# A change to a kernel

A Trainium2 kernel in Tile. Each change is traced through the code before it is run; then its result is given, and at the end why.

## The inputs

From the reference program:

~~~python
D_MODEL = 2048
BATCH = 1
SEQ = 512
DEPTH = 1
HEAD_DIM = 128
N_HEADS = D_MODEL // HEAD_DIM
N_HEADS_A = N_HEADS // 2
N_HEADS_B = N_HEADS - N_HEADS_A
WIDTH_A = N_HEADS_A * HEAD_DIM
WIDTH_B = N_HEADS_B * HEAD_DIM
DIL_CONFIGS = ((128, 1), (512, 4), (2048, 16))
DIL_BLOCK = 128
NSA_KV_GROUPS = 2
NSA_HPG = N_HEADS_B // NSA_KV_GROUPS
KV_WIDTH_B = NSA_KV_GROUPS * HEAD_DIM
CMP_BLOCK = 32
CMP_STRIDE = 16
CMP_HIDDEN = 2 * HEAD_DIM
SEL_BLOCK = 64
SEL_TOP_N = 16
SEL_FORCED_LOCAL = 2
SEL_Q_CHUNK = 64
FORCE_BONUS = 1.0e3
WIN_SIZE = 512
WIN_BLOCK = 128
N_GATES = 3
FFN_HIDDEN = -(-(8 * D_MODEL) // (3 * 256)) * 256
RMS_EPS = 1e-6
NEG_INF = -1e30
COL_SIZES = (WIDTH_A, WIDTH_A, WIDTH_A,
             WIDTH_B,
             KV_WIDTH_B, KV_WIDTH_B,
             KV_WIDTH_B, KV_WIDTH_B,
             KV_WIDTH_B, KV_WIDTH_B,
             N_HEADS_B * N_GATES)
P_IN = sum(COL_SIZES)
kernel_name = "hybrid_dilated_nsa_swiglu_block"
def setup_inputs(seed: int = 0) -> dict:
    key = jax.random.key(seed)
    ks = jax.random.split(key, 20)
    f32 = jnp.float32
    nrm = lambda k, shape, fan_in: jax.random.normal(k, shape, f32) * (fan_in ** -0.5)
    gain = lambda k, shape: 1.0 + 0.02 * jax.random.normal(k, shape, f32)
    return {
        "x": jax.random.normal(ks[0], (BATCH, SEQ, D_MODEL), f32),
        "norm1_g": gain(ks[1], (DEPTH, D_MODEL)),
        "w_in": nrm(ks[2], (DEPTH, D_MODEL, P_IN), D_MODEL),
        "cmp_pe_k": 0.1 * jax.random.normal(ks[3], (DEPTH, CMP_BLOCK, HEAD_DIM), f32),
        "cmp_w1_k": nrm(ks[4], (DEPTH, CMP_BLOCK * HEAD_DIM, CMP_HIDDEN), CMP_BLOCK * HEAD_DIM),
        "cmp_w2_k": nrm(ks[5], (DEPTH, CMP_HIDDEN, HEAD_DIM), CMP_HIDDEN),
        "cmp_pe_v": 0.1 * jax.random.normal(ks[6], (DEPTH, CMP_BLOCK, HEAD_DIM), f32),
        "cmp_w1_v": nrm(ks[7], (DEPTH, CMP_BLOCK * HEAD_DIM, CMP_HIDDEN), CMP_BLOCK * HEAD_DIM),
        "cmp_w2_v": nrm(ks[8], (DEPTH, CMP_HIDDEN, HEAD_DIM), CMP_HIDDEN),
        "grp_norm_a": gain(ks[9], (DEPTH, WIDTH_A)),
        "grp_norm_b": gain(ks[10], (DEPTH, WIDTH_B)),
        "w_out": nrm(ks[11], (DEPTH, WIDTH_A + WIDTH_B, D_MODEL), WIDTH_A + WIDTH_B),
        "norm2_g": gain(ks[12], (DEPTH, D_MODEL)),
        "w_gate": nrm(ks[13], (DEPTH, D_MODEL, FFN_HIDDEN), D_MODEL),
        "w_up": nrm(ks[14], (DEPTH, D_MODEL, FFN_HIDDEN), D_MODEL),
        "w_down": nrm(ks[15], (DEPTH, FFN_HIDDEN, D_MODEL), FFN_HIDDEN),
        "final_g": gain(ks[16], (D_MODEL,)),
    }
def setup_inputs(seed=0):
    import zlib
    import numpy as np
    out = dict(_drawn_inputs(seed))
    spreads = {}
    factors = {'norm1_g': 2.71,
     'cmp_pe_k': 8.0,
     'grp_norm_a': 15.389,
     'grp_norm_b': 15.802,
     'norm2_g': 5.2,
     'final_g': 8.433,
     'cmp_pe_v': 3.109}
    for name, (base, spread) in spreads.items():
        noise = np.random.default_rng([zlib.crc32(name.encode()), seed]).standard_normal(out[name].shape)
        drawn = base * np.exp(spread * noise) if base else spread * noise
        out[name] = __import__('jax').numpy.asarray(drawn.astype(out[name].dtype))
    for name, factor in factors.items():
        out[name] = (out[name] * factor).astype(out[name].dtype)
    return out
~~~

## The kernel

This version passes the check below. Parts that the changes do not touch are left out, as marked.

~~~python
import math
from collections import deque
from contextlib import ExitStack
import numpy as np
import concourse.bass as bass
import concourse.tile as tile
from concourse import mybir
from concourse._compat import with_exitstack
F32 = mybir.dt.float32
F32R = mybir.dt.float32r
AF = mybir.ActivationFunctionType
OP = mybir.AluOpType
S = 512
# ... lines 14 to 16 left out
NH = 8
# ... lines 18 to 36 left out
M = 7
MC = 128 * M
def pair_units(x, y, i):
    return [("pair", x, y, i, n) for n in range(4)]
def plan():
# ... lines 42 to 44 left out
        for half in range(2):
# ... lines 46 to 56 left out
    for half in (1, 0):
        p += [("out", nb, half) for nb in (range(KB) if half else PASS2)]
# ... lines 59 to 63 left out
IN_OFF = {"ks": OFF_KS, "kw": OFF_KW, "vs": OFF_VS, "vw": OFF_VW, "qb": OFF_QB, "qa": OFF_QA,
          "ka": OFF_KA, "va": OFF_VA}
@with_exitstack
def block_kernel(ctx: ExitStack, tc: tile.TileContext, xt, wst, wdn, smalls, wg, w2c, bias, ident_in, out):
# ... lines 68 to 70 left out
    pe, act, dve, pool_e, sp = nc.tensor, nc.scalar, nc.vector, nc.gpsimd, nc.sync
    base = ctx.enter_context(tc.tile_pool(name="base", bufs=1))
    wp = ctx.enter_context(tc.tile_pool(name="wp", bufs=1))
    ps = ctx.enter_context(tc.tile_pool(name="ps", bufs=1, space=bass.MemoryType.PSUM))
    mem = ctx.enter_context(tc.tile_pool(name="mem", bufs=1, space=bass.MemoryType.DRAM))
    kept_o = [mem.tile([128, S], F32, name=f"o{i}") for i in range(KB)]
    kept_hs = [mem.tile([128, S], F32, name=f"res{nb}") for nb in range(KB)]
    kept_acc = mem.tile([128, 2, S], F32, name="squares")
# ... lines 79 to 88 left out
    slot = {x: base.tile([128, KB * S + 64], F32R, name="a" + x) for x in "hl"}
    ah = slot["h"][:, MH:MH + KB * S].rearrange("p (a b) -> p a b", b=S)
    al = slot["l"][:, ML:ML + KB * S].rearrange("p (a b) -> p a b", b=S)
# ... lines 92 to 94 left out
    warm = ps.tile([128, 512], F32, tag="misc", name="warm")
    for _ in range(12):
# ... lines 97 to 100 left out
    RB = 5
    def load_to(n):
        while state["dma"] < min(n, len(units)):
            u = state["dma"]
            t = wp.tile([128, 1024], F32, tag="raw", name="raw", bufs=RB)
            for k in range(2 if u < TWO else 1):
                c = slice(512 * k, 512 * k + 512) if u < TWO else slice(0, 1024)
                sp.dma_start(t[:, c], wst[u][:, c])
# ... lines 109 to 117 stand in the diff
    lag = deque()
    def wsplit(even):
        return both(wp, 512, MH if even else WH, tag="w", name="w", bufs=5)
    class Job:
# ... lines 122 to 124 left out
        def first(self):
# ... lines 126 to 130 left out
            for h, l, src, sign in self.parts():
                act.activation(h, src, AF.Copy, scale=sign)
        def parts(self):
            at = 0
            for src, sign in self.src() if self.pieces else [(self.src(), 1.0)]:
                c = slice(at, at + src.shape[-1])
                at = c.stop
                yield self.h[:, c], self.l[:, c], src, sign
        def second(self):
            for h, l, src, sign in self.parts():
                if sign < 0:
# ... lines 142 to 146 left out
    class Twin:
# ... lines 148 to 153 left out
        def first(self):
# ... lines 155 to 166 left out
    PAIR = ("P1", "P5", "P2", "P6", "X", "P7", "P3", "Y", "P4")
# ... lines 168 to 227 left out
    pos = {"half": 0}
# ... lines 229 to 240 left out
    def later(n, f):
        i = len(lag)
        while i and lag[i - 1][0] > pos["half"] + n:
            i -= 1
        lag.insert(i, (pos["half"] + n, f))
# ... lines 246 to 279 left out
    class Spread:
        def __init__(self, col):
            self.col, self.n = col, col.shape[-1]
        def __call__(self, copy=True, tag="misc", bufs=1, room=False):
            pb = ps.tile([128, 512], F32, tag=tag, name="prb", bufs=bufs)
            for t in range(self.n):
                pe.matmul(pb[:, 128 * t:128 * t + 128], self.col[:, t:t + 1].to_broadcast([128, 128]), ident,
# ... lines 287 to 289 left out
            if not copy:
                return pb
            act.activation(self.r[:, :128 * self.n], pb[:, :128 * self.n], AF.Copy)
# ... lines 293 to 295 left out
    def split_act(i, src, gain, n=0):
# ... lines 297 to 300 left out
        if n:
            later(n, low)
# ... lines 303 to 305 left out
    ap_ = attn.enter_context(tc.tile_pool(name="attn", bufs=1))
    AREAS = {"T2": (32, 0), "T3": (0, 0), "T4": (0, 32)}
    def area(tag, dtype=F32R):
        front, behind = AREAS[tag]
        n = 2 * M * 256
        return ap_.tile([128, front + n + behind], dtype, tag=tag, name=tag)[:, front:front + n]
    early = {n: area(n, d) for n, d in (("T2", F32R), ("T3", F32), ("T4", F32))}
    osb = {}
    gates = ap_.tile([128, 4, 32], F32, name="gates")[:, :, :24]
    kc = sm[:, SM_PK:SM_PK + 64]
    cmp_ = ExitStack()
    cp = cmp_.enter_context(tc.tile_pool(name="cmp", bufs=1))
    kvs = cp.tile([128, 2, 2, 16, 2, 2, 32], F32R, name="kvs")
    wgs = early["T2"][:, :KB * 48].rearrange("p (a i b) -> p a i b", i=2, b=24)
    xsq, wgt = early["T3"][:, :S], early["T3"][:, S:S + KB * 24].rearrange("p (a b) -> p a b", b=24)
    w2 = base.tile([128, S], F32, tag="r", name="w2", bufs=2).rearrange("p (a b) -> p a b", a=4)
    hids = {0: cp.tile([128, 256], F32, name="hids")}
    hidt = {0: cp.tile([128, 2, 1, 64], F32, name="hidt")}
    LO, HI = slice(0, 256), slice(256, 512)
# ... lines 325 to 342 stand in the diff
        if k:
            dve.tensor_tensor(xsq, xsq, t, op=OP.add)
    for k in range(KB):
        x = xc.pop(k)
        split_act(k, x, sm[:, SM_G1 + k:SM_G1 + k + 1])
        later(0 if k < KB - 1 else -1, lambda k=k, x=x: square(k, x))
# ... lines 349 to 354 left out
        run_unit([(pc[n], ah[:, k, :], al[:, k, :], k == 0, k == KB - 1) for n in range(4)])
# ... lines 356 to 358 left out
    split_to(pos["half"] + 4)
    r1 = Rsqrt(tokens(xsq), D)
    pg = ps.tile([128, 512], F32, tag="o", name="pg")
# ... lines 362 to 368 left out
    def kv_low():
        if pend:
            l, u, h = pend.pop()
# ... lines 372 to 378 stand in the diff
        tv = kv_src[0].rearrange("p (i c) -> p i c", i=16)
        c = (SM_PK, SM_PV)[s] + 16 * v
        u = cp.tile([128, S], F32, tag="ku", name="ku", bufs=3)
        uv = u.rearrange("p (i c) -> p i c", i=16)
        n = 32 - v
        if v:
            pool_e.memset(uv[:, :, 31:], 0.0)
# ... lines 386 to 389 left out
        pend.append((l, uv, h))
    kv_src = [None]
    for s in range(2):
        for g in range(2):
            for v in range(2):
                tasks.append(lambda s=s, g=g, v=v: kv_part(s, g, v))
# ... lines 396 to 398 left out
    raw = []
    def mix_load(i):
# ... lines 401 to 404 left out
        if i in (4, 6):
            t = late["pool"].tile([128, 2 * S + 64], F32, tag="qb" if i == 4 else "qa", name="mxy")
            x, y = t[:, :S], t[:, S:2 * S]
        else:
            x, y = (late["pool"].tile([128, S], F32, tag="e3", name="mx") if p is late else
                    ap_.tile([128, S], F32, tag="slots", name="mx") if p is ap_ else
                    cp.tile([128, S], F32, tag="ku", name="mx", bufs=3)
                    for p in ((ap_, late) if i == 5 else (ap_, cp) if i % 2 else (cp, cp)))
        mix_in[i] = x, y
        pool_e.dma_start(x, xt[i])
        pool_e.dma_start(y, xt[M + i])
    def raw_load():
        for n, tag in enumerate(("ka", "va")):
            t = late["pool"].tile([128, 2 * S + 64], F32, tag=tag, name="raw1")[:, :2 * S]
            raw.append(t.rearrange("p (i h c) -> p i h c", h=2, c=256))
            for i in range(2):
                pool_e.dma_start(t[:, S * i:S * i + S], xt[2 * n + i])
# ... lines 422 to 475 left out
            if hooks[0] > 1:
                mixes.popleft()()
# ... lines 478 to 484 stand in the diff
        t = gated[0]
        p = ps.tile([128, 4, 128], F32, tag="misc", name="pgt")
# ... lines 487 to 492 left out
    def w1_unit(n):
        s, i = divmod(n, 8)
        if n == 0:
            hid[0] = ps.tile([128, 512], F32, tag="t", name="phid", bufs=2)
            hid[1] = ps.tile([128, 512], F32, tag="t", name="phid", bufs=2)
        p = hid[s]
        for k in range(2):
            h, l = next_half()
            for a in range(2):
# ... lines 502 to 504 left out
                pe.matmul(p[:, :256], kvs[:, s, v, r, :, :, :], wh, start=(q == 0), stop=False, skip_group_check=True)
                pe.matmul(p[:64, :256], kvs[:, s, v, r, 0, :, :], wl, start=False, stop=(q == 31),
# ... lines 507 to 513 stand in the diff
        for hb in range(2):
            for i in range(2):
                pe.matmul(pt[:, 64 * hb:64 * hb + 64], hids[s][:, 128 * hb:128 * hb + 128],
                          ident[:, 64 * i:64 * i + 64], start=(i == 0), stop=(i == 1))
        if s:
            hidt[1] = late["pool"].tile([128, 384], F32, tag="e1", name="hidt").rearrange(
# ... lines 520 to 530 left out
        p2 = ps.tile([128, 512], F32, tag="misc", name="pcmp")
# ... lines 532 to 545 left out
    def in_unit(p, half, between=0):
        subs = [(p, ah[:, 8 * half + k, :], al[:, 8 * half + k, :], half == 0 and k == 0,
                 half == 1 and k == 7) for k in range(8)]
# ... lines 549 to 552 left out
    def compression(n):
        for _ in range(n):
# ... lines 555 to 558 left out
    def kvq(tag):
        return ap_ if tag[1] in "sw" else late["pool"]
    def pair_unit(x, y, at=None):
        a, b = proj_block(), proj_block()
        dve.memset(b[:, HI], 0.0)
        place_of = {"P1": (a, LO), "P2": (a, LO), "P3": (a, HI),
                    "P6": (b, LO), "P7": (b, LO), "P4": (b, LO), "P5": (b, HI)}
        operand = {"P1": "B11", "P2": "B21", "P3": "B22", "P4": "T4", "P5": "T1", "P6": "T2", "P7": "T3"}
        s = ap_.tile([128, 2, 256], F32, tag="slots", name="slots")
        def add(o, p, q):
            dve.tensor_tensor(o, p, q, op=OP.add)
        for name in PAIR:
# ... lines 571 to 581 left out
            for part in (range(4), range(4, M)):
                h, l = next_half()
                now_in[0] = 1
                for n, k in enumerate(part):
                    w = slice(128 * n, 128 * n + 128)
                    mm(p[:, c], h[:, w], l[:, w], th[:, k, :], tl[:, k, :], name == "P1" and k == 0,
                       name in ("P3", "P4") and k == M - 1)
                if part.stop < M:
                    side_hook[0](1)
            if name == "P1":
# ... lines 592 to 595 left out
            elif name == "P6":
                add(s[:, 0, :], s[:, 1, :], b[:, LO])
            elif name == "P7":
                add(b[:, HI], s[:, 1, :], b[:, LO])
            elif name == "P3":
                add(a[:, HI], a[:, HI], s[:, 0, :])
                x(a)
            elif name == "P4":
                now_in[0] = 0
                y(b)
            if at:
                at(name)
            if name != "P4":
# ... lines 609 to 615 stand in the diff
            dve.scalar_tensor_tensor(t, p, scale, r1, op0=OP.mult, op1=OP.mult)
        if tag == "ks":
            kv["all"] = ap_.tile([128, KALL], F32R, tag="kall", name="kall")
        if tag in ("ks", "kw"):
            h, l = (kv["all"][:, at:at + S] for at in K_AT[tag])
        else:
            h, l = both(kvq(tag), S, MH if tag[0] == "k" else WH, tag=tag, name=tag)
        def parts():
            act.activation(h, t, AF.Copy)
            dve.tensor_tensor(l, t, h.bitcast(F32), op=OP.subtract)
            if tag == "kw":
                fh, fl = (kv["all"][:, at:at + 128] for at in K_FRONT)
                act.activation(fh, t[:, :128], AF.Copy)
                dve.tensor_tensor(fl, t[:, :128], fh.bitcast(F32), op=OP.subtract)
        if side_hook[0] is step:
            cur["after"].append(parts)
# ... lines 632 to 639 stand in the diff
        p = ps.tile([128, 512], F32, tag="misc", name="pv")
        for b in range(4):
            pe.transpose(p[:, 128 * b:128 * b + 128], t[:, 128 * b:128 * b + 128], ident)
        h, l = both(kvq(tag), S, WH, tag=tag, name=tag)
        act.activation(h, p, AF.Copy)
# ... lines 645 to 654 stand in the diff
            self.gate, self.o, self.first, self.last, self.done = gate, o, first, last, done
            self.e = {}
            self.rows = []
            self.begin = now[0] + {"sel": 2, "dil": 3.5}.get(kind, 1.5)
            self.s_steps = ([lambda: self.s([3])] + [lambda t=t: self.joint(t) for t in (2, 1, 0)] if kind == "sel" else
                            [lambda: self.s([3]), lambda: self.s([2]),
                             lambda: self.s([1, 0] if kind == "dil" else [1])])
            self.t_steps = [self.cmp_t, self.cmp_pv] if kind == "cmp" else [
                lambda: self.t([3]), lambda: (self.t([2]), self.t([1, 0])), self.pv]
        def scaled(self, rows, tiles=(), n=0):
# ... lines 665 to 669 left out
            self.rows.append(f)
            later(now_in[0] + n, f)
# ... lines 672 to 679 left out
        def room(self, t):
            n = (512, 384, 384)[3 - t]
            e = late["pool"].tile([128, n], F32, tag=f"e{t}", name="e")
# ... lines 683 to 685 left out
                    self.e[u] = e[:, o:o + 128 * (u + 1)]
                o += 128 * (u + 1)
        def soft(self, todo, then=None):
# ... lines 689 to 698 stand in the diff
                for a, p, t, (m, den) in todo:
                    et = a.e[:, t, :8 * t + 7] if a.kind == "cmp" else a.e[t]
                    act.activation(et, et, AF.Exp, bias=m, scale=-1.0, accum_out=den)
                own = {}
                for a, p, t, (m, den) in todo:
                    if a.kind != "cmp":
                        own.setdefault(a, []).append((t, rows(a, t, den)))
                for a, fs in own.items():
                    a.scaled(lambda fs=fs: [f() for _, f in fs], [t for t, _ in fs])
                if then:
                    then()
            cur["after"].append(exps)
        def stats(self):
            st = late["pool"].tile([128, 4], F32, tag="st", name="st", bufs=4)
            return [(st[:, 2 * c:2 * c + 1], st[:, 2 * c + 1:2 * c + 2]) for c in range(2)]
        def s(self, tiles):
            p = ps.tile([128, 512], F32, tag="sc", name="psc", bufs=2)
# ... lines 716 to 720 left out
            for t, st in zip(tiles, self.stats()):
# ... lines 722 to 724 left out
                todo.append((self, p[:, o:o + 128 * (t + 1)], t, st))
                o += n
            self.soft(todo)
        def joint(self, t):
            p = ps.tile([128, 512], F32, tag="sc", name="psc", bufs=2)
            c, w = self.cmp, self.win
# ... lines 731 to 736 left out
            if t == 2:
                c.e = late["pool"].tile([128, 4, 32], F32, tag="ec", name="ec")
                c.st = late["pool"].tile([128, 8], F32, tag="stc", name="stc", bufs=2)
# ... lines 740 to 743 left out
            if t == 1:
                pe.matmul(p[:, n:n + 32], q[:, 384:], c.k, start=True, stop=True)
                todo.append((c, p[:, n:n + 32], 3, cst[3]))
            if t == 0:
                if "e0" not in late:
                    late["e0"] = late["pool"].tile([128, 128], F32, name="e0")
# ... lines 750 to 843 left out
    def waiting():
        return any(a.kind != "cmp" for _, a in cur["ready"])
    def advance():
        for _ in range(2):
            turn = cur["turn"]
            cur["turn"] ^= 1
            if turn == 0:
                if cur["t"] is None and cur["ready"] and now[0] - cur["ready"][0][0] >= (4 if cur["ready"][0][1].kind == "cmp" else 3):
# ... lines 852 to 855 left out
                if a is not None:
# ... lines 857 to 859 left out
                    if is_pv and (now[0] - cur["tat"] < (2 if a.kind == "cmp" else 2.5) or (a.v is not None and not a.v.ready())):
# ... lines 861 to 870 left out
            else:
# ... lines 872 to 881 left out
                if a is not None:
                    t = cur["t"]
                    if t is not None and t.kind != "cmp" and a.kind != "cmp" and cur["ti"] <= min(cur["si"], 1):
                        continue
                    a.s_steps[cur["si"]]()
                    cur["si"] += 1
# ... lines 888 to 893 stand in the diff
        return False
    def idle():
        return not queue and not cur["after"] and cur["s"] is None and cur["t"] is None and not cur["ready"]
# ... lines 897 to 905 left out
    def head_done(i, grp):
        def f(p):
            if "oh" not in late:
                late["oh"] = base.tile([128, S], F32, tag="r", name="oh", bufs=2)
            osb[i] = o = back(7) if i == 7 else late["oh"]
# ... lines 911 to 917 stand in the diff
                later(0, lambda: dve.tensor_tensor(a, a, t, op=OP.add))
            else:
                how = {} if first_acc[grp] else {"accum_op": OP.add}
# ... lines 921 to 928 stand in the diff
        split_act(i, osb[8 + i], sm[:, SM_GB + i:SM_GB + i + 1], int(2 < i < 7))
    def last_pair(name):
        if name == "P6":
# ... lines 932 to 934 left out
            for i, n in enumerate((2, 3, 4, 5, 6, 6, 7)):
                later(n, lambda i=i: second_group(i))
            rest["own"] = lambda: second_group(7)
        elif name == "P7":
# ... lines 939 to 941 left out
        elif name == "P4":
# ... lines 943 to 945 left out
    def kv_in(name, sign=None):
        def f(p):
            if name[0] == "k":
# ... lines 949 to 958 stand in the diff
            return
        for name in ("ks", "kw", "vs", "vw"):
            p = proj_block()
            for half in range(2):
                if name == "kw" and half:
# ... lines 964 to 970 left out
                in_unit(p, half, W1_AFTER[name][half][0])
                if w1:
                    if name == "ks" and half == 0:
                        gates_out()
                    n = W1_AFTER[name][half][1]
# ... lines 976 to 982 left out
    late["pool"] = attn.enter_context(tc.tile_pool(name="attn2", bufs=1))
    et_h, et_l = (t.rearrange("p (a b) -> p a b", b=128) for t in both(late["pool"], 13 * 128, MH, name="et"))
    late["e3"] = late["pool"].tile([128, 4, 3, 32], F32, name="ecs")
    dve.memset(late["e3"], 0.0)
    dve.memset(et_h[:, 11, :].bitcast(F32), 0.0)
    dve.memset(et_l[:, 11, :].bitcast(F32), 0.0)
    for _ in range(2):
        queue.appendleft(Turn(lambda: next(comp[1], None)))
    side_hook[0] = step
    for j in range(NH):
# ... lines 993 to 1000 stand in the diff
            if j % 4 == 0:
                kh, kl = (kv["all"][:, at + 128:at + 160] for at in K_FRONT)
                act.activation(kh, kc[:, 32 * g:32 * g + 32], AF.Copy)
                dve.tensor_tensor(kl, kc[:, 32 * g:32 * g + 32], kh.bitcast(F32), op=OP.subtract)
            sel = Att("sel", q, kv["ks"], kv["vs"], bb, 3 * j + 1, o, True, False)
            sel.cmp = Att("cmp", q, kc[:, 32 * g:32 * g + 32], V(et_h[:96, 7 + 3 * g, :]), bb, 3 * j, o, False, False)
            sel.win = Att("win", q, kv["kw"], kv["vw"], bb, 3 * j + 2, o, False, True, head_done(8 + j, 1))
# ... lines 1008 to 1010 left out
            queue.append(sel)
            queue.append(sel.win)
        def take_ka(p):
            k = evac(p, "ka")
# ... lines 1015 to 1021 stand in the diff
        if j:
            pair_unit(take_qb, lambda p: took.update(q=evac(p, "qa", -SCALE)))
        else:
# ... lines 1025 to 1030 left out
            for n, f in ((1, lambda: raw_scale(0)), (2, lambda: raw_diff(0)), (2, lambda: mix_step(4, SCALE_X)),
                         (3, lambda: mix_step(4, SUMS)), (3, lambda: raw_scale(1)), (4, lambda: mix_step(4, HIGHS)),
                         (4, lambda: raw_diff(1)), (4, lambda: first_term(0, 2, 0)), (5, lambda: mix_step(4, LOWS)),
                         (5, lambda: mix_step(5, SCALE_X)), (5, lambda: first_term(2, 2, 0)),
                         (5, lambda: first_term(0, 2, 1)), (6, lambda: mix_step(5, SUMS)),
                         (6, lambda: mix_step(6, SCALE_X)), (7, lambda: mix_step(5, HIGHS)),
                         (7, lambda: mix_step(6, SUMS)), (7, lambda: first_term(2, 2, 1)),
                         (8, lambda: mix_step(6, HIGHS)), (8, lambda: mix_step(6, LOWS)),
                         (8, lambda: took.update(q=evac(first_q["qa"], "qa", SCALE))),
                         (9, lambda: mix_step(5, LOWS)), (9, lambda: first_term(4, 2, 0)),
                         (9, lambda: first_term(6, 1, 0)), (10, lambda: first_term(4, 2, 1)),
                         (10, lambda: first_term(6, 1, 1))):
                later(n, f)
            first_q = {x: proj_block() for x in ("qb", "qa")}
            for half in range(2):
                for x in ("qb", "qa"):
                    in_unit(first_q[x], half)
                    if half and x == "qb":
                        take_qb(first_q[x])
        pair_unit(take_ka, take_va, last_pair if end else None)
    cur["gap"] = 0.5
    fin = []
    def load_fin(n):
        while len(fin) < min(n, KB // 2):
            k = 2 * len(fin)
            fin.append(wp.tile([128, 1024], F32, tag="raw", name="fin", bufs=RB))
            sp.dma_start(fin[-1].rearrange("p (n c) -> p n c", n=2), wdn[NPH - 1, k:k + 2].rearrange("n p c -> p n c"))
    ORDER0 = ("P1", "P5", "P2", "P7", "P4", "P6", "P3")
    ORDER = ("P1", "P4", "P6", "P5", "P7", "P2", "P3")
    ORDER1 = ("P1", "P4", "P2", "P6", "P5", "P7", "P3")
    def order(f):
        return ORDER0 if not f else ORDER1 if f in (1, 5, 9, 13, 17) or 4 < f <= FB - PH and f % PH in (3, 0) else ORDER
    def quad_jobs(f, names):
# ... lines 1064 to 1068 left out
        def fetch(o, i, k):
            return lambda: pool_e.dma_start(o(), wst[u + i][:, 512 * k:512 * k + 512], accum_op=OP.add)
# ... lines 1071 to 1073 left out
        for k in range(2):
            A11, A21, A22, A12 = (lambda i=i, k=k: q(i, k) for i in range(4))
            if f == 0:
                r["P1", k] = Job(A11, load=None if k else nxt(-1), post=fetch(A11, 1, k))
                r["P5", k] = Job(A21, post=fetch(A21, 0, k))
                r["P7", k] = Job(A11)
                r["P2", k] = Job(A12)
                r["P4", k] = Job(A22, prep=comb(A12, A21))
                r["P6", k] = Job(A21)
                r["P3", k] = Job(A12)
            elif order(f) == ORDER1 and f % PH in (3, 0):
                r["P1", k] = Job(A11)
                r["P4", k] = Job(A22, post=comb(A21, A22))
                r["P6", k] = Job(A22, prep=lambda a=A11, b=A21, o=A22: dve.tensor_tensor(o(), a(), b(), op=OP.add),
                                 post=fetch(A11, 1, k))
                r["P5", k] = Job(A21)
                r["P7", k] = Job(A11)
                r["P2", k] = Job(A12)
                r["P3", k] = Job(A12, prep=comb(A12, A22))
            else:
                r["P1", k] = Job(A11, post=comb(A11, A21))
                r["P4", k] = Job(A22, post=comb(A21, A22))
                r["P6", k] = Job(A22, prep=comb(A22, A11))
                r["P5", k] = Job(A21)
                r["P7", k] = Job(A11)
                r["P2", k] = Job(A12)
                r["P3", k] = Job(A12, prep=comb(A12, A22))
# ... lines 1101 to 1107 left out
        else:
            r["P7", 1].post = lambda: load_fin(RB - 2)
            r["P3", 1].post = lambda: load_fin(RB)
        r["P1", 0].even = f in (0, 2) or f % 2 == 1 or f % PH == 0 and f > 0
# ... lines 1112 to 1119 left out
    DTIME = {"P1": 0, "P2": 3, "P6": 4, "P5": 6, "P7": 8, "P3": 9, "P4": 12}
    second = {}
    def quarter(p, k, name):
# ... lines 1123 to 1132 left out
        return {"P1": (lambda: q(0), None, sums13), "P2": (lambda: q(3), None, None),
                "P6": (lambda: second[k], sum2, None), "P5": (lambda: q(1), None, None),
                "P7": (lambda: q(0), None, None), "P3": (lambda: q(3), sum4, None),
                "P4": (lambda: q(2), None, lambda: load_to(u + RB + 1))}[name]
    def downs(p, items, even=False):
        sched.append(("s", p, items))
        jobs.append(Twin([quarter(p, k, name) for k, name in items], even))
    st = {}
    sched = []
    for f in range(FB):
        qj = quad_jobs(f, order(f))
        p = f // PH - 1
        for i, name in enumerate(order(f)):
            seq = sorted(((k, n) for k in range(8) for n in DTIME), key=lambda x: 7 * x[0] + DTIME[x[1]])
            if name == "P3" and f and f % PH == 0:
                downs(p, seq[:1], True)
            sched.append(("q", f, name))
            jobs += qj[2 * i:2 * i + 2]
            if name == "P3" and f and f % PH == 0:
                for n in range(1, len(seq) - 1, 2):
                    downs(p, seq[n:n + 2], n == 19)
            if name == "P1" and f > PH and f % PH == 1:
                downs(p, seq[-1:])
    for nb in range(KB):
        jobs.append(Job(lambda nb=nb: fin[nb // 2][:, 512 * (nb % 2):512 * (nb % 2) + 512], dst=kept(nb),
# ... lines 1158 to 1164 stand in the diff
    def close_attention():
        side_hook[0] = lambda: None
        def norms():
            r = rest["r"] = Rsqrt(tokens(places[-2]) + tokens(places[-1]), NH * HD)
# ... lines 1169 to 1176 left out
        def close():
# ... lines 1178 to 1185 left out
            for tag in ("ft", "early"):
                for _ in range(2):
                    ffn.tile([128, S], F32, tag=tag, name=tag, bufs=2)
            rest["hsp"] = ExitStack()
            rest["hs"] = rest["hsp"].enter_context(tc.tile_pool(name="hsp", bufs=1)).tile([128, KB, S], F32, name="hs")
            for nb in range(KB):
                sp.dma_start(rest["hs"][:, nb, :], xt[nb])
            for nb, p in pab:
                later(nb // 2, lambda nb=nb, p=p: add_b(nb, p))
        for i in range(8):
            later(i // 2, lambda i=i: split_act(8 + i, osb[i], sm[:, SM_GA + i:SM_GA + i + 1]))
        for n, f in zip(CLOSE, (norms, turn_a, turn_q, close)):
            later(n, f)
# ... lines 1199 to 1204 left out
        dve.tensor_tensor(h, h, rest["a"], op=OP.mult)
        dve.tensor_tensor(p, p, rest["q"], op=OP.mult)
        dve.tensor_tensor(h, h, p, op=OP.add)
# ... lines 1208 to 1214 stand in the diff
        for n in range(2):
            if not s:
                sets.append(next_half())
            if s == 3 and not n:
# ... lines 1219 to 1221 left out
                third = ps.tile([128, 512], F32, tag="sc", name="pab", bufs=2)
                run_unit([(third, ah[:, k, :], al[:, k, :], k == 0, False) for k in range(4)])
            h, l = sets[n]
            mm3(first[n], h[:, 128 * s:128 * s + 128], l[:, 128 * s:128 * s + 128], ah[:, 4 + s, :], al[:, 4 + s, :],
                False, s == 3)
        side_hook[0]()
    pab.extend(enumerate(first))
    for nb in range(2, KB):
# ... lines 1230 to 1234 left out
        else:
            p = out_unit(1, ("proj", "sc", "t")[nb // 2 % 3])
        if "hs" in rest:
            later(0, lambda nb=nb, p=p: add_b(nb, p))
        else:
            pab.append((nb, p))
# ... lines 1241 to 1243 left out
    def ft(name="ft"):
        return ffn.tile([128, S], F32, tag="ft", name=name, bufs=2)
    def early():
        return ffn.tile([128, S], F32, tag="early", name="early", bufs=2)
# ... lines 1248 to 1258 left out
    def terms(nb):
        h, k, n = hs[:, nb, :], hs[:, nb % 8, :], nb % 8
        g, gk = gain2(nb), gain2(nb % 8)
        sq = ps.tile([128, S], F32, tag="sc", name="sq", bufs=2)
        t = ps.tile([128, S], F32, tag="t", name="tm", bufs=2)
# ... lines 1264 to 1301 left out
    for i in range(KB):
        nb = PASS2[i]
        p = out_unit(0)
        later(0, lambda nb=nb, p=p: dve.tensor_tensor(hs[:, nb, :], hs[:, nb, :], p, op=OP.add))
        for i, f in enumerate(terms(nb)):
            later(i + 1, f)
    for n in range(8):
# ... lines 1309 to 1316 stand in the diff
    RESIDUAL = {f: 2 * i for i, f in enumerate((5, 6, 9, 10, 13, 14, 17, 18))}
    def product(f, name):
        key = {"P2": "P1", "P3": "P6" if f else "P3"}.get(name, name)
        if key == name:
            st[key] = banks[name]
# ... lines 1322 to 1334 left out
    def soon(n, f):
        ticks["due"].append((ticks["n"] + n, f))
# ... lines 1337 to 1339 left out
    def down7(p, k, name, wh, wl):
        if not roles:
            seed = ps.tile([128, 512], F32, tag="misc", name="pd")
            pe.matmul(seed[:, :256], ident, sm[:, :1].to_broadcast([128, 256]), start=True, stop=True)
            roles.append((banks["P3"], banks["P4"], seed, ps.tile([128, 512], F32, tag="t", name="pd", bufs=2)))
            roles.append((banks["P1"], banks["P5"], banks["P7"], banks["P6"]))
        b1, b2, b3, b4 = (b[:, :256] for b in roles[k % 2])
        o = {"P1": b1, "P2": b1, "P6": b2, "P3": b2, "P7": b3, "P4": b3, "P5": b4}[name]
        th, tl = parts[name]
        for i in range(2):
            c = slice(128 * i, 128 * i + 128)
            mm(o, wh[:, c], wl[:, c], th[:, i, :], tl[:, i, :], i == 0 and name in ("P1", "P5"), i == 1)
# ... lines 1352 to 1355 left out
        def add(x, q, n):
            how = {"accum_op": OP.add} if p else {}
            return lambda s=sums[x]: pool_e.dma_start(kept_sums[k][:, q:q + n, :], s, **how)
        if name == "P1":
            copy(b2, b1)()
        elif name == "P6":
# ... lines 1362 to 1417 left out
    def finish(f, g, u, c):
# ... lines 1419 to 1424 left out
        if wait:
            later(wait - 1, silu)
# ... lines 1427 to 1439 left out
    held = {}
# ... lines 1441 to 1464 left out
            dve.tensor_tensor(g[:, LO], x("P1"), st["r2"][:, LO], op=OP.mult)
# ... lines 1466 to 1511 left out
    for kind, a, b in sched:
# ... lines 1513 to 1523 left out
        if (f, name) in AWAY:
            first, n, at = AWAY[f, name]
# ... lines 1526 to 1537 left out
        if f and name in ("P1", "P6"):
            o = {"P1": "P6", "P6": "P7"}[name]
            st[o] = banks[o]
            act.activation(st[o][:, :256], st[name][:, :256], AF.Copy)
        if f == 0:
            if name == "P7":
# ... lines 1544 to 1546 left out
                later(1, lambda r=r: st.update(inv=Spread(r.z), r2=Spread(r.y)))
            if name == "P6":
# ... lines 1549 to 1553 left out
                later(5, lambda: act.activation(inv, pinv, AF.Copy))
                st["u"] = early()
            if name in ("P1", "P6", "P3"):
                later(0 if name == "P1" else 1, lambda name=name: after(0, name))
        elif name in ("P1", "P6", "P7", "P2", "P3"):
            later({(FB - 1, "P2"): 0, (FB - 1, "P3"): 3}.get((f, name), 1), lambda f=f, name=name: after(f, name))
    def last():
# ... lines 1561 to 1576 left out
        def square(nb, th):
# ... lines 1578 to 1581 left out
            else:
                t = sqt[:, (LO, HI)[nb % 2]]
                act.activation(t, h, AF.Square)
                if nb < KB - 1:
                    (dve if nb > 12 else pool_e).tensor_tensor(sacc[:, c], sacc[:, c], t, op=OP.add)
            act.activation(h, h, AF.Copy, scale=sm[:, SM_GF + nb:SM_GF + nb + 1])
        r = None
# ... lines 1589 to 1595 stand in the diff
                for i in range(PH):
                    mm3(p[:, :256], wh[:, 128 * i:128 * i + 128], wl[:, 128 * i:128 * i + 128],
                        ah[:, 12 + i, c], al[:, 12 + i, c], i == 0, i == PH - 1)
# ... lines 1599 to 1601 left out
                for _ in range((1, 0, 2)[(2, 4).index(nb) + 1 if th and nb in (2, 4) else 0]):
# ... lines 1603 to 1608 left out
                sq.append((nb, th))
# ... lines 1610 to 1624 left out
def _constants():
# ... lines 1626 to 1631 left out
    bias = np.zeros((16, 128, 512), np.float32)
    for j in range(8):
        sa, sb = slopes[2 * j], slopes[2 * j + 1]
        bias[j] = np.where(mult > 0, sa * r - logm, BIG)
        bias[8 + j] = np.where(r >= 0, sb * r, BIG)
    return ident, bias
def _layout(a):
# ... lines 1639 to 1644 left out
    wst = np.empty((len(units), 128, 1024), np.float32)
# ... lines 1646 to 1670 left out
        wst[i] = b.reshape(128, 1024)
# ... lines 1672 to 1682 left out
    ident, bias = _constants()
    return {"xt": xt, "wst": wst, "wdn": wdn, "smalls": sm, "wg": wg, "w2c": w2, "bias": bias, "ident_in": ident}
_OUT = (2, 128, KB, 256)
def kernel(**inputs):
# ... lines 1687 to 1692 left out
    for name, a in laid.items():
        arrays[f"in_{name}_dram"] = a
        args.append(nc.dram_tensor(f"in_{name}_dram", a.shape, mybir.dt.from_np(a.dtype),
                                   kind="ExternalInput").ap())
    args.append(nc.dram_tensor("out_0_dram", _OUT, F32, kind="ExternalOutput").ap())
# ... lines 1698 to 1703 left out
~~~

## The check

Each version is built for the chip and then run in the instruction-level simulator with its race detector on. The run must end, and the outputs must be finite and agree with the reference within bounds. A version can fail by a data race, a semaphore race, a deadlock, NaN or inf, wrong values, a read of memory that it has not written, or a refusal by the build. The simulator fills memory that was never written with NaN and refuses most reads of bytes that still belong to an earlier tile. Tile gives a tile its slot at its first write; tiles of one tag take their slots in the order in which the code first writes them, while other ready work may be reordered; a deadlock over slots is found when the kernel is built.

## Change 1, to the kernel above

~~~diff
--- before.py
+++ after.py
@@ -109,9 +109,13 @@
             raws[u] = t
             state["dma"] += 1
             if units[u][0] == "pair" and units[u][4] == 0:
-                pool_e.dma_start(t[:, :MC], wst[u + 3][:, :MC], accum_op=OP.add)
+                later(5 if pos["half"] else 0, lambda t=t, u=u: pool_e.dma_start(t[:, :MC], wst[u + 3][:, :MC], accum_op=OP.add))
             if units[u] == ("quad", 0, 1):
                 pool_e.dma_start(t, wst[u + 1], accum_op=OP.add)
+    banked = [0]
+    def proj_block(name="pp"):
+        banked[0] ^= 1
+        return ps.tile([128, 512], F32, tag="pa" if banked[0] else "pb", name=name)
     late = {}
     jobs = []
     todo_b = deque()
@@ -325,18 +329,18 @@
     mixed = {}
     for n, b, c in (("B11", 0, LO), ("T1", 0, HI), ("B21", M, LO), ("B22", M, HI)):
         mixed[n] = tuple(a[:, b:b + M, c] for a in (ah, al))
-    def tmp(name="tmp"):
-        return ap_.tile([128, S], F32, tag="tmp", name=name, bufs=3)
+    def tmp(n, name="tmp"):
+        return ap_.tile([128, S], F32, tag=f"tmp{n}", name=name)
     act.dma_start(sm, smalls)
     xc = {}
     def load_x(k):
-        t = tmp("xc")
+        t = tmp(k % 3, "xc")
         sp.dma_start(t, xt[k])
         xc[k] = t
     load_x(0)
     load_to(1)
     load_x(1)
-    pc = [ps.tile([128, 512], F32, tag=t, name="pc", bufs=2) for t in ("proj", "proj", "sc", "sc")]
+    pc = [proj_block(), proj_block()] + [ps.tile([128, 512], F32, tag="sc", name="pc", bufs=2) for _ in range(2)]
     def square(k, x):
         t = xsq if k == 0 else cp.tile([128, S], F32, tag="ku", name="xsq", bufs=3)
         act.activation(t, x, AF.Square)
@@ -372,7 +376,7 @@
             dve.tensor_tensor(l, u, h.bitcast(F32), op=OP.subtract)
     def kv_part(s, g, v):
         if not v:
-            kv_src[0] = tmp()
+            kv_src[0] = tmp(1 + g)
             dve.tensor_tensor(kv_src[0].rearrange("p (i c) -> p c i", i=16),
                               pc[2 * s + g].rearrange("p (c i) -> p c i", i=16),
                               r1.rearrange("p (c i) -> p c i", i=16), op=OP.mult)
@@ -478,7 +482,7 @@
     side_hook[0] = task
     gated = []
     def gates_in():
-        gated.append(tmp())
+        gated.append(tmp(0))
         dve.tensor_tensor(gated[0][:48, :], pg[:48, :], r1[:48, :], op=OP.mult)
     tasks.insert(2, gates_in)
     def gates_out():
@@ -507,7 +511,7 @@
                           skip_group_check=True)
         if i == 7:
             if s:
-                hids[1] = tmp("hids")[:, :256]
+                hids[1] = tmp(1, "hids")[:, :256]
             act.activation(hids[s], p[:, :256], AF.Copy)
     def compressed(s):
         pt = ps.tile([128, 512], F32, tag="misc", name="phidt")
@@ -609,7 +613,7 @@
                 side_hook[0](0.25 * (M - 4))
     now_in = [0]
     def evac(p, tag, scale=None, keep=False):
-        t = tmp()
+        t = tmp(0 if tag in ("qb", "ks") else 1)
         if scale is None:
             dve.tensor_tensor(t, p, r1, op=OP.mult)
         else:
@@ -632,8 +636,8 @@
         else:
             parts()
         return (h, l, t) if keep else (h, l)
-    def evac_v(p, sign=1.0):
-        t = tmp()
+    def evac_v(p, n, sign=1.0):
+        t = tmp(n)
         dve.scalar_tensor_tensor(t, p, sign, r1, op0=OP.mult, op1=OP.mult)
         return t
     def v_turn(t, tag):
@@ -645,10 +649,11 @@
         dve.tensor_tensor(l, p, h.bitcast(F32), op=OP.subtract)
         return (h, l)
     SCALE = -1.0 / math.sqrt(HD)
+    biases = {}
     def load_bias(i):
-        b = late["pool"].tile([128, 512], F32, tag="bias", name="bias", bufs=2)
+        b = late["pool"].tile([128, 512], F32, tag=f"bias{i // 8}", name="bias")
         sp.dma_start(b, bias[i])
-        return b
+        biases[i] = b
     class Att:
         def __init__(self, kind, q, k, v, bias_t, gate, o, first, last, done=None):
             self.kind, self.q, self.k, self.v, self.bias = kind, q, k, v, bias_t
@@ -689,10 +694,10 @@
             for a, p, t, st in todo:
                 if a.kind == "cmp":
                     n = 8 * t + 7
-                    dve.tensor_tensor_reduce(a.e[:, t, :n], p[:, :n], a.bias[:, 415 - 128 * t:512:16], 1.0, 1e29,
+                    dve.tensor_tensor_reduce(a.e[:, t, :n], p[:, :n], biases[a.bias][:, 415 - 128 * t:512:16], 1.0, 1e29,
                                              OP.add, OP.min, st[0])
                 else:
-                    dve.tensor_tensor_reduce(a.e[t], p, a.bias[:, 384 - 128 * t:512], 1.0, 3e38, OP.add, OP.min, st[0])
+                    dve.tensor_tensor_reduce(a.e[t], p, biases[a.bias][:, 384 - 128 * t:512], 1.0, 3e38, OP.add, OP.min, st[0])
             def rows(a, t, den):
                 return lambda: a.scale_rows(a.e[t], den, t, a.kind == "win")
             def exps():
@@ -888,6 +893,8 @@
                     if cur["si"] == len(a.s_steps):
                         cur["s"] = None
                         cur["ready"].append((now[0], a))
+                        if a.kind in ("win", "dil") and a.bias % 8 < NH - 1:
+                            later(1, lambda: load_bias(a.bias + 1))
                         if a.kind == "sel":
                             cur["ready"].append((now[0], a.cmp))
                     return True
@@ -911,7 +918,7 @@
             act.activation(o, p, AF.Copy)
             if i not in (7, 15):
                 pool_e.dma_start(kept_o[i], o)
-            t = tmp("osq")
+            t = tmp(2, "osq")
             act.activation(t, p, AF.Square)
             a = places.get(late_acc[grp])
             if a is not None:
@@ -921,8 +928,6 @@
                 pool_e.dma_start(kept_acc[:, grp, :], t, **how)
                 first_acc[grp] = False
         return f
-    def proj_block(upto=None):
-        return ps.tile([128, 512], F32, tag="proj", name="pp", bufs=2)
     def second_group(i):
         while 8 + i not in osb:
             step()
@@ -949,10 +954,12 @@
                 kv[name] = evac(p, name, sign)
             else:
                 v = kv[name] = V()
-                t = evac_v(p, sign or 1.0)
+                t = evac_v(p, {"vs": 0, "vw": 2 - kv_at[0]}[name], sign or 1.0)
                 queue.append(Turn(lambda: setattr(v, "x", v_turn(t, name))))
         return f
+    kv_at = [0]
     def kv_group(g, w1):
+        kv_at[0] = g
         if g:
             for x, y in (("ks", "kw"), ("vs", "vw")):
                 pair_unit(kv_in(x), kv_in(y, -1.0))
@@ -993,8 +1000,10 @@
         if j == 4:
             kv_group(1, False)
         g = j // 4
-        bb = load_bias(8 + j)
-        ba = load_bias(j)
+        bb, ba = 8 + j, j
+        if not j:
+            load_bias(bb)
+            load_bias(ba)
         def take_qb(p):
             q = evac(p, "qb", SCALE, True)
             o = {}
@@ -1015,7 +1024,7 @@
             v = took["v"] = V()
             queue.append(Att("dil", took["q"], k, v, ba, None, {}, True, True, head_done(j, 0)))
         def take_va(p):
-            t = evac_v(p, -1.0)
+            t = evac_v(p, 1, -1.0)
             queue.append(Turn(lambda t=t, v=took["v"]: setattr(v, "x", v_turn(t, "va"))))
         took = {}
         end = j == NH - 1
@@ -1158,7 +1167,7 @@
                         post=(lambda nb=nb: load_fin(nb // 2 + LA + 1)) if nb % 2 else None))
     state["total"] = len(jobs)
     def out_unit(half, tag="proj"):
-        p = ps.tile([128, 512], F32, tag=tag, name="pab", bufs=2)
+        p = proj_block("pab") if tag == "proj" else ps.tile([128, 512], F32, tag=tag, name="pab", bufs=2)
         c = 8 - 8 * half
         run_unit([(p, ah[:, c + k, :], al[:, c + k, :], k == 0, k == 7) for k in range(8)])
         return p
@@ -1208,7 +1217,7 @@
     side_hook[0] = last_steps
     term = {}
     pab = []
-    first = [ps.tile([128, 512], F32, tag="proj", name="pab", bufs=2) for _ in range(2)]
+    first = [proj_block("pab") for _ in range(2)]
     run_unit([(first[n], ah[:, s, :], al[:, s, :], s == 0, False) for n in range(2) for s in range(4)])
     sets = []
     for s in (0, 1, 2, 3):
@@ -1309,8 +1318,8 @@
         later(4 + n, lambda n=n: high("B22", n, hs[:, 8 + n, HI], gain2(8 + n)))
         later(5 + n, lambda n=n: low("B22", n, hs[:, 8 + n, HI], gain2(8 + n)))
     OPERAND = {"P1": "B11", "P2": "B21", "P3": "B22", "P4": "T4", "P5": "T1", "P6": "T2", "P7": "T3"}
-    banks = {n: ps.tile([128, 512], F32, tag=t, name=n, bufs=2)
-             for n, t in (("P1", "proj"), ("P7", "proj"), ("P4", "sc"), ("P6", "sc"), ("P3", "t"))}
+    banks = {n: ps.tile([128, 512], F32, tag=t, name=n, bufs=2) for n, t in (("P4", "sc"), ("P6", "sc"), ("P3", "t"))}
+    banks.update({n: proj_block(n) for n in ("P1", "P7")})
     banks["P5"] = ps.tile([128, 512], F32, tag="o", name="P5")
     SEEDED = ("P6", "P7")
     AWAY = {(1, "P1"): (0, 16, 0)}
@@ -1589,7 +1598,8 @@
         for th in range(2):
             c = (LO, HI)[th]
             for nb in range(KB):
-                p = ps.tile([128, 512], F32, tag=("proj", "sc", "t")[nb % 3], name="pl", bufs=2)
+                p = (ps.tile([128, 512], F32, tag=("sc", "t")[nb % 3 - 1], name="pl", bufs=2) if nb % 3 else
+                     proj_block("pl"))
                 if not th:
                     w[nb] = next_half()
                 wh, wl = w[nb]
~~~

### Trace

1. The hunks in order.
   - `load_to`: the accumulating DMA for a pair's unit 0 moves from immediate issue to `later(5 …)`. `proj_block` moves up and alternates the one-buffer PSUM tags `pa`/`pb`.
   - `tmp` takes an index. Tags `tmp0`–`tmp2` with one buffer each replace `tmp` with three. `load_x` uses `k % 3`, and `pc` uses `proj_block`.
   - `kv_part` takes `tmp(1 + g)`, gates 0, `hids[1]` 1, `evac` 0 for `qb`/`ks` and otherwise 1, `evac_v` an explicit index, `osq` 2.
   - Bias tiles live in dict `biases` under tags `bias0`/`bias1`. `Att.bias` becomes an integer. The next load is queued when a `win` or `dil` finishes its s steps.
   - `out_unit`, `first`, `banks` and `pl` move from `proj` to `proj_block`.

2. PSUM total. Printed tags were misc 1, o 1, proj 2, sc 2, t 2: eight banks. They become misc 1, o 1, pa 1, pb 1, sc 2, t 2: eight again, the number the Trainium skill gives per partition. Every printed `proj` allocation is converted. In `out_unit` the string "proj" is only a selector. In `last`, `nb % 3` of 1 gives "sc", 2 gives "t" and 0 gives `proj_block`, the old mapping.

3. Question: can strict alternation stall where a two-slot pool would not? That needs tile k-2 to outlive tile k-1.
   - Startup: pc0 in pb or pa, pc1 in the other. `kv_part` reads `pc[2 * s + g]` in that order, so the first is freed first.
   - Group 0: `ks, kw, vs, vw` are taken one at a time, each filled by both `in_unit` halves before its evacuation.
   - j = 0: `first_q` takes qb, qa. `take_qb` runs at qb's second half and qa is evacuated by `later(8)`. The next pair's `a` takes qb's bank, and `b`, with its memset, takes qa's. Four `in_unit` calls are eight halves, so qa's evacuation falls due as the pair starts. It does not need `b`.
   - Middle pair: `x(a)` after P3 precedes `y(b)` after P4.
   - Out pass: nb 0 and 1 hold the two banks, 2–5 use sc and t, and 6 and 7 return; `add_b` is queued for nb 0 and 1 first. In PASS2 each block is consumed at `later(0)`.
   - FFN: P1 and P7 hold one tag each until `pl`.
   Release order equals allocation order up to the FFN, so the rotation is unchanged.

4. The `tmp` tags, same bytes (3 × 2048 per partition). `load_x` with k % 3 is the old rotation: x0, x1, x2, x0.
   - `kv_src`: tmp1, tmp2, tmp1, tmp2, each copied out by its parts before the next of that tag is required. Gates hold tmp0 until `gates_out`, after `ks` half 0; the `ks` evacuation follows after half 1.
   - `hids[1]` holds tmp1 from W1 unit 15 until `compressed(1)`, which may run as a Turn later. Group 0's `vw` avoids it with `2 - kv_at[0]` = 2. `kw` in group 0 runs `parts()` at once, since `side_hook[0]` is `task` there and not `step`. `vs` uses tmp0.

5. Does the kept qb tile in tmp0 block anything? `evac(p, "qb", SCALE, True)` is read through the `joint` steps. The next tmp0 writer is qb of j+1, or `ks` at j = 4, two pair units later: 2 × 16 = 32 halves. Were a `joint` step still outstanding, the evacuation would wait on score matmuls. By data, those need only the `sc` banks, old q and k, and nothing from the new evacuation, so likely no cycle forms. At j = 4, `vs` follows `ks` by a pair, and qb4 follows again.

6. tmp1 carries qa, ka, va, then qa, with kw and vw before qa at j = 4. The readers of qa and ka are `parts` in `cur["after"]`, and va's is the `v_turn` transpose. Each depends on its own tile only, plus `misc` or its `both` slot, not on the next evacuation. tmp2 carries `osq`: the reader is a queued add or a DMA into `kept_acc`, and neither needs the next square. Serialisation may cost time but closes no loop on the printed lines.

7. Bias life. For j = 0, `load_bias(8)` fills bias1 and `load_bias(0)` fills bias0. Head 8's tile is read by `sel`, its `cmp` inside `joint`, then `win`, all in `soft` at trace time. The reload hangs on `win` completing its s steps, and `queue.append(sel)` stands before `queue.append(sel.win)`, so every read of the tile is recorded before its replacement is requested. `dil` alone reads `ba`. The last trip, j = 7, is excluded by `a.bias % 8 < NH - 1`.
   The lambda captures `a` late, yet `return True` ends that invocation of `advance`, so `a` keeps its value.

8. Question: can head j+1 look up `biases` before the `later(1)` load runs? That would be a KeyError. The queue order is sel j, win j, dil j, va Turn, sel j+1. Between win j and sel j+1 lie three `dil` s steps; between dil j and dil j+1 lie sel and win. The load needs only one half to pass. The drain `while 8 + i not in osb: step()` can step without a half passing, but it starts in the last ka/va pair, and the only load still relevant is 15 or 7, requested by head 6. Head 7's qb pair came a whole pair earlier. The exact pacing is in left-out lines, so a small doubt stays here.

9. The delayed accumulate. Unit u reuses the slot of unit u-5. With two halves per unit and splits about three halves ahead, the load is recorded near position 2(u-4) = 2u-8, and the accumulate near 2u-2. The first split of unit u, which P5 reads, is near 2u-1. In pair stretches a group of four units spans 16 halves, so the margin grows. The accumulate is therefore recorded before the read, and Tile orders plain load, accumulate and split on the same tile. `t=t, u=u` binds both values. Gpsimd is the legal engine for an accumulating DMA, by the Trainium skill. The exact `load_to` calls for pairs are left out.

10. Weighing. No printed line yields a cycle, a stale read or a ninth bank. The riskiest new access is `biases[a.bias]`, closed by the order of sel, win and dil in the queue against a one-half delay. Next is the five-half delay, closed by the five-deep raw ring. The forecast is a pass.

Verdict before the run: it passes the check (chance of passing: 80 in 100).

### Result

The version deadlocked.

~~~text
DeadlockException: Deadlock detected!
Tile raw_1642 (needed by I-1643, InstDMACopy from kernel.py::108) is waiting for a slot of tag 'raw' (without tag= or offset=, a tile's tag is its name) of pool 'wp' (bufs=5); all of that tag's slots are held by raw_1289, raw_1358, raw_1399, raw_1448, raw_1640.
Tile pp_1495 (needed by I-1496, InstMemset from kernel.py::567) is waiting for a slot of tag 'pb' of pool 'ps' (bufs=1); all of that tag's slots are held by pp_1288.
If the tiles on a line above must be live at the same time, raise bufs= for their tag or give some of them another tag.
  line 1708, in kernel: with tile.TileContext(nc) as tc:
~~~

## Trying a fix

The memset I-1496, `dve.memset(b[:, HI], 0.0)`, waits for `pb`, held by pp_1288. Counting `proj_block` calls, `pc`, ks/kw, vs/vw and first_q fall on pa/pb in turn, so pp_1288 is first_q's qa and the pair's `b` inherits its bank. Qa's evacuation is queued by `later(8, ...)` and likely recorded after that memset, behind it on the vector engine. P5 needs the memset, so weight splits stop and raw_1642 waits for raw_1289 and four others. With two `proj` slots, the memset made `b` the first written and gave it qb's free bank; `a` took qa's. Fixed tags follow call order instead. A repair can give `b` qb's bank; swapping the two calls does so without moving the memset. The other printed pairs of calls are written in call order or zeroed by no early memset.

~~~diff
--- before.py
+++ after.py
@@ -564,5 +564,5 @@
         return ap_ if tag[1] in "sw" else late["pool"]
     def pair_unit(x, y, at=None):
-        a, b = proj_block(), proj_block()
+        b, a = proj_block(), proj_block()
         dve.memset(b[:, HI], 0.0)
         place_of = {"P1": (a, LO), "P2": (a, LO), "P3": (a, HI),
~~~

At the first pair `b` takes `pa`, freed by qb's evacuation before the memset, while P1 waits for qa's evacuation in `pb`, which no longer stands behind a blocked memset. In later pairs `b` follows the old `b`, whose evacuation is recorded at P4 before the next memset. Eight banks remain. The main risk is hidden behind this fault: `tmp1` keeps va's tile until its queued transpose, and left-out pacing must record that before the next qa evacuation. Chance of passing: 72 in 100.

The patched version passed the check.

The run confirms that exchanging the two calls is enough; it does not show when qa's evacuation was recorded or how the raw stall arose, which the try guessed from left-out lines; the patched version was not run on a chip. The patch cures the fault and keeps every hunk. In the first pair P1's matmul waits for qa's evacuation, as it did before the change. No other place needs mending on the printed lines.

## Why change 1 failed

The deciding rule is the stated one for Tile: a tile gets its slot at its first write, not at the `tile()` call. Under the single tag `proj`, with two buffers, the order of the calls in `a, b = proj_block(), proj_block()` did not matter. The early memset could use whichever bank was free, and the deferred evacuation of qa had to be done only before P1's matmul. That protected these lines before the change; `pa` and `pb` turned the order of the calls into a choice of bank.

On a chip. The build stops while the instructions are being ordered, so no program exists and nothing reaches a chip.

The trace in hindsight. Step 3 stood at the place and closed it wrongly. It wrote that "`b`, with its memset, takes qa's", which is true of the changed version but not of the one before it, where `b` took qb's. It added that the evacuation "does not need `b`", which is true of its data but leaves out the order of the two on the vector engine. The conclusion "the rotation is unchanged" is false. Its opening test, that a stall "needs tile k-2 to outlive tile k-1", already numbered the tiles by allocation. It compared the order of allocation with the order of release, and assumed that two one-buffer tags behave like one two-buffer tag.

The printed code shows the other order: the memset follows the two calls at once, while `a` is first written inside the product loop, after `next_half()`. Step 3 also put the evacuation "as the pair starts" without asking on which side of the memset it falls. The patched version leaves that delay alone and changes only which of the two banks each tile takes.

Step 10's "No printed line yields a cycle" fell with this. The accesses it ranked riskiest, `biases[a.bias]` and the delayed accumulate, are not named in the message, and the patched version passes with both as the change wrote them.

To carry over. When a shared multi-buffer tag is split into one-buffer tags handed out in turn, list the tiles by first write instead of by allocation. For each early first write such as a memset, check that the last reader of the tile that holds the slot does not itself have to wait behind that write; a reader recorded before it is safe in this respect.
